# A change to a kernel

A Trainium2 kernel in Tile. Each change is traced through the code before it is run; then its result is given, and at the end why.

## The inputs

From the reference program:

~~~python
D_MODEL = 1024
BATCH = 1
SEQ = 512
DEPTH = 1
MEM_LEN = 256
ML_HEADS = 4
ML_DQK = 64
ML_DV = 128
ML_CONV = 4
ML_CHUNK = 64
ML_W = ML_HEADS * ML_DV
ML_QK_W = 2 * ML_HEADS * ML_DQK
RW_HEADS = 8
RW_DH = 64
RW_W = RW_HEADS * RW_DH
RW_DECAY_LORA = 64
RW_AAA_LORA = 64
RW_GATE_LORA = 128
RW_IN_W = 3 * RW_W + RW_DECAY_LORA + RW_AAA_LORA + RW_GATE_LORA
RW_SIZES = (RW_W, RW_W, RW_W, RW_DECAY_LORA, RW_AAA_LORA, RW_GATE_LORA)
RW_GN_EPS = 64e-5
CA_HEADS = 4
CA_DH = 128
CA_W = CA_HEADS * CA_DH
N_BRANCH = 3
IN_SIZES = (ML_QK_W, ML_W, ML_W, ML_HEADS, ML_HEADS, RW_IN_W, CA_W, N_BRANCH * D_MODEL)
D_IN = sum(IN_SIZES)
N_EXPERTS = 32
TOP_K = 4
D_FF = 1024
SWIGLU_LIMIT = 7.0
SWIGLU_ALPHA = 1.702
MOE_BLOCK = 128
DN_ALPHA = (2 * DEPTH) ** 0.25
DN_BETA = (8 * DEPTH) ** -0.25
LN_EPS = 1e-5
kernel_name = 'hybrid_mlstm_rwkv7_xattn_moe_deepnorm'
~~~

The reference program's inputs, by name, type and shape:

~~~text
x: float32 [1, 512, 1024]
mem: float32 [1, 256, 1024]
ln_in_g: float32 [1024]
ln_in_b: float32 [1024]
mem_ln_g: float32 [1024]
mem_ln_b: float32 [1024]
w_in: float32 [1, 1024, 6920]
ml_conv_w: float32 [1, 4, 512]
ml_conv_b: float32 [1, 512]
ml_ig_b: float32 [1, 4]
ml_fg_b: float32 [1, 4]
ml_norm_g: float32 [1, 512]
rw_mu: float32 [1, 1792]
rw_w0: float32 [1, 512]
rw_w_up: float32 [1, 64, 512]
rw_a0: float32 [1, 512]
rw_a_up: float32 [1, 64, 512]
rw_g_up: float32 [1, 128, 512]
rw_kk: float32 [1, 512]
rw_ka: float32 [1, 512]
rw_rk: float32 [1, 8, 64]
rw_ln_g: float32 [1, 512]
rw_ln_b: float32 [1, 512]
ca_w_kv: float32 [1, 1024, 1024]
gate_b: float32 [1, 3072]
w_br_ml: float32 [1, 512, 1024]
w_br_rw: float32 [1, 512, 1024]
w_br_ca: float32 [1, 512, 1024]
w_o: float32 [1, 1024, 1024]
ln1_g: float32 [1, 1024]
ln1_b: float32 [1, 1024]
router_w: float32 [1, 1024, 32]
router_b: float32 [1, 32]
w_gu: float32 [1, 32, 1024, 2048]
b_gu: float32 [1, 32, 2048]
w_dn: float32 [1, 32, 1024, 1024]
b_dn: float32 [1, 32, 1024]
ln2_g: float32 [1, 1024]
ln2_b: float32 [1, 1024]
~~~

## The kernel

This version passes the check below. Parts that the changes do not touch are left out, as marked.

~~~python
from contextlib import ExitStack
import numpy as np
import concourse.bass as bass
import concourse.bacc as bacc
import concourse.tile as tile
from concourse import mybir
from concourse._compat import with_exitstack
from concourse.bass_utils import run_bass_kernel_spmd
from concourse.masks import make_identity
F32 = mybir.dt.float32
F32R = mybir.dt.float32r
I32 = mybir.dt.int32
U32 = mybir.dt.uint32
AF = mybir.ActivationFunctionType
OP = mybir.AluOpType
# ... lines 16 to 22 left out
NE = 32
DFF = 1024
P = 128
# ... lines 26 to 46 left out
def kernel_fn(ctx, tc, A, out, dbg=None, upto=99):
    nc = tc.nc
    V, G, SC, PE = nc.vector, nc.gpsimd, nc.scalar, nc.tensor
# ... lines 50 to 52 left out
    wr = ctx.enter_context(tc.tile_pool(name="wr", bufs=1, side="right"))
    wrs = ctx.enter_context(ExitStack())
    sp = wrs.enter_context(tc.tile_pool(name="sp", bufs=1, side="right"))
    psum = ctx.enter_context(tc.tile_pool(name="psum", bufs=1, space=PSUM))
# ... lines 57 to 65 left out
    def split(H, L, src):
        act(H, src, AF.Copy)
        V.tensor_tensor(L, src, H.bitcast(F32), op=OP.subtract)
# ... lines 69 to 80 left out
    def params(eng, names):
        for n, c in PARAMS:
            if n in names:
                o = POFF[n] - (0 if n in first else 32)
                eng.dma_start(pin[n not in first][o:o + c, :], flat(A[n]).rearrange("(r c) -> r c", c=P))
# ... lines 86 to 91 left out
    G.memset(ones, 1.0)
    mhalf = const.tile([P, 16], F32, name="mhalf")
    G.memset(mhalf, -0.5)
    ident = const.tile([P, P], F32, name="ident")
    make_identity(nc, ident)
    def rsq(o, var, eps, n):
        G.tensor_scalar(o, var, eps, None, op0=OP.add)
        G.tensor_tensor(o, o, mhalf[:, 0:n], op=OP.pow)
# ... lines 100 to 108 left out
    def ln_hat(dst, src, s):
        V.tensor_scalar(dst, src, s[0], s[1], op0=OP.subtract, op1=OP.mult)
# ... lines 111 to 114 left out
    G.iota(idx_pm, pattern=[[1, P]], base=0, channel_multiplier=-1, allow_small_or_imprecise_dtypes=True)
    pcol = const.tile([P, 1], F32, name="pcol")
    G.iota(pcol, pattern=[[0, 1]], base=0, channel_multiplier=1, allow_small_or_imprecise_dtypes=True)
    frow = const.tile([P, P], F32, name="frow")
    G.iota(frow, pattern=[[1, P]], base=0, channel_multiplier=0, allow_small_or_imprecise_dtypes=True)
    def pv(name, i=0, n=1):
        return par[:, POFF[name] + i:POFF[name] + i + n]
    class Order:
# ... lines 123 to 125 left out
        def spawn(self, *gens):
            for g in gens:
                self.live.append([g, self.now])
# ... lines 129 to 182 left out
    def bcast(t, ap, eng=nc.gpsimd):
        n = ap.shape[-1]
        eng.dma_start(t, bass.AP(tensor=ap.tensor, offset=ap.offset, ap=[[0, P], [1, n]]))
# ... lines 186 to 198 left out
    def unit(name, src, c0, x, evac, n=S, ready=yes, K=D):
        kt = K // P
        w = 1024 // kt
        def load():
            raw = wr.tile([P, kt, w], F32, name="wraw", tag="wraw", bufs=WB)
            nc.sync.dma_start(raw, src[:, c0:c0 + w].rearrange("(k p) c -> p k c", p=P))
            return raw
        def prep():
            raw = early.pop(name, None)
            raw = load() if raw is None else raw
            H = wr.tile([P, kt, w], F32R, name="wH", tag="wH", bufs=2)
            L = wr.tile([P, kt, w], F32R, name="wL", tag="wL", bufs=2)
            split(H, L, raw)
            return H, L
        def go(u):
            H, L = u["w"]
            xx = x()
            for q in range(0, w, P):
                ps = mmps()
                for k in range(kt):
                    m3(ps[:, 0:n], (H[:, k, q:q + P], L[:, k, q:q + P]),
# ... lines 220 to 227 left out
        S_.units.append(dict(name=name, prep=prep, run=go, ready=ready, load=load))
# ... lines 229 to 231 left out
    WB, RB, LH, LL = 3, (10, 10, 1), 3, 2
# ... lines 233 to 245 left out
    def ln_T(tiles, dst, g, b, k):
# ... lines 247 to 253 left out
        V.tensor_tensor(dst[1][:, k, :], f[:, 0:n], dst[0][:, k, :].bitcast(F32), op=OP.subtract)
# ... lines 255 to 257 left out
    before = const.tile([P, P], F32, name="before")
# ... lines 259 to 271 left out
        V.tensor_scalar(before, idx_pm, 0.0, None, op0=OP.is_gt)
        V.tensor_scalar(cum, idx_pm, 0.0, None, op0=OP.is_ge)
        pmod = const.tile([P, 1], F32, name="pmod")
        V.tensor_scalar(pmod, pcol, 64.0, -64.0, op0=OP.is_ge, op1=OP.mult)
        V.tensor_tensor(pmod, pmod, pcol, op=OP.add)
# ... lines 277 to 280 left out
        V.tensor_scalar(pdiv, pcol, 64.0, None, op0=OP.is_ge)
# ... lines 282 to 284 left out
    def ln_x():
        yield LX[0]
        s = []
        for i, t in enumerate(xin):
            mu, rs = ln_stats(t, ld)
            nm = ld.tile([P, 1], F32, name="nm", tag="nm", bufs=4)
            G.tensor_scalar(nm, mu, rs, -1.0, op0=OP.mult, op1=OP.mult)
            s.append((t, rs, nm))
# ... lines 293 to 308 left out
        for i in (2, 0, 3, 1):
            e = V if i < 2 else G
# ... lines 311 to 376 left out
    G.memset(fgb, 0.0)
# ... lines 378 to 380 left out
    G.memset(ZT, 0.0)
# ... lines 382 to 391 left out
    for i in range(2):
        G.memset(shs[i][:, 0:1], 0.0)
        G.memset(ws[i][:, :, 0:1], 0.0)
# ... lines 395 to 408 left out
    G.memset(oneh, 0.0)
    G.memset(oneh[:, :, 0:1], 1.0)
# ... lines 411 to 460 left out
        V.tensor_tensor(kn, kn, a, op=OP.mult)
# ... lines 462 to 465 left out
        V.tensor_tensor(k, k, a, op=OP.mult)
# ... lines 467 to 495 left out
    def ev_conv(j):
        def ev(ps, _):
            xp = sp.tile([P, S + 3], F32, name="xp", tag="xp")
            G.memset(xp[:, 0:3], 0.0)
# ... lines 500 to 545 left out
    def ml_gates(gr):
# ... lines 547 to 558 left out
        V.tensor_scalar(den, y, 2.0, None, op0=OP.add)
        V.reciprocal(den, den)
        V.tensor_tensor(z, y, den, op=OP.mult)
        V.tensor_tensor(z2, z, z, op=OP.mult)
# ... lines 563 to 567 left out
        V.tensor_tensor(sr, sr, z, op=OP.mult)
        V.scalar_tensor_tensor(lf, f, 0.0, sr, op0=OP.min, op1=OP.subtract)
# ... lines 570 to 577 left out
        V.tensor_tensor(at_, ig, Bt, op=OP.subtract)
# ... lines 579 to 594 left out
    S_.units.append(dict(name="ifg", prep=gate_prep, run=gate_run, ready=yes))
# ... lines 596 to 614 left out
    def branch(b, w, q):
        def ev(ps, jj):
            j = 2 * q + jj
            g = gts.pop((b, j), None)
# ... lines 619 to 647 left out
    def inverse():
# ... lines 649 to 662 left out
        for j in range(31):
# ... lines 664 to 667 left out
            V.tensor_tensor(X[:, j + 1:32, 0:m], X[:, j + 1:32, 0:m], o, op=OP.subtract)
# ... lines 669 to 705 left out
    def ca_scores(hd, ps):
        for i in range(4):
# ... lines 708 to 717 left out
            ps.append(p)
# ... lines 719 to 827 left out
    def normed(i, ops):
# ... lines 829 to 840 left out
        V.tensor_tensor(on, on, mv[:, :, 0:1].to_broadcast([P, 8, 64]), op=OP.subtract)
        V.tensor_tensor(on, on, rs.unsqueeze(2).to_broadcast([P, 8, 64]), op=OP.mult)
# ... lines 843 to 849 left out
    def states():
        St = None
        for c in range(8):
# ... lines 853 to 856 left out
            SM, UV, QKt, RT, MT = ch.pop(c)
# ... lines 858 to 916 left out
    lg, posm, msum = (rt.tile([P, 4, NE], F32, name=n) for n in ("lg", "posm", "msum"))
    mask = [rt.tile([P, NE], F32, name=f"mask{i}") for i in range(2)]
# ... lines 919 to 924 left out
    info = rt.tile([P, 4, NE, 4], F32R, name="info")
    G.memset(info.bitcast(F32), 0.0)
    for i in range(4):
        V.tensor_scalar(info[:, i, :, 0], ones[:, 0:NE], pcol, i * P + 0.0, op0=OP.add, op1=OP.add)
    rwt = rt.tile([P, 8, NE], F32, name="rwt")
    c0 = rt.tile([P, NE], F32, name="c0")
    c1 = rt.tile([P, NE], F32, name="c1")
    x1_d = dram.tile([S + 1, D], F32, name="x1_d")
    acc_d = dram.tile([S + 1 + P, D], F32, name="acc_d")
    def load(b, src):
        h, ts = htile(), []
        for j in range(4):
            ts.append(spt())
# ... lines 938 to 951 left out
    def ml_weights(hd, W):
# ... lines 953 to 955 left out
        for i in range(4):
# ... lines 957 to 960 left out
            V.tensor_scalar(e[:, t0:], mb[:, t0:], at_[:, i, hd:hd + 1], 0.0, op0=OP.subtract, op1=OP.max)
# ... lines 962 to 964 left out
            G.affine_select(W[:, w0:w0 + P], W[:, w0:w0 + P], pattern=[[1, P]], compare_op=OP.is_ge,
                            fill=0.0, base=0, channel_multiplier=-1)
            yield 0.7
    def ml_out(hd, W, hn):
# ... lines 969 to 971 left out
        of = mq.tile([P, 4, P], F32, name="of", tag="of", bufs=1)
# ... lines 973 to 989 left out
        for t in range(4):
            V.tensor_scalar(hn[:, t, :], of[:, t, :], mv[:, t, 0:1], c[:, 3, t:t + 1], op0=OP.subtract, op1=OP.mult)
# ... lines 992 to 1000 left out
    def ml():
# ... lines 1002 to 1010 left out
        for n in range(6):
# ... lines 1012 to 1014 left out
            if 0 <= n - 1 < 4:
                hns[n - 1] = mq.tile([P, 4, P], F32, name="hn", tag="hn", bufs=2)
                yield from ml_out(n - 1, Ws.pop(n - 1), hns[n - 1])
            if n - 2 >= 0:
# ... lines 1019 to 1021 left out
                yield from ml_end(n - 2, hns.pop(n - 2), h)
        hs[0] = h
        flags["h0"] = 1
    def router():
# ... lines 1026 to 1029 left out
        G.memset(z, 0.0)
# ... lines 1031 to 1036 left out
        wb = sp.tile([P, 8, NE], F32, name="wb")
        for o, n in ((wb, "ln1_b"), (rwt, "ln1_g")):
            V.tensor_tensor(o, rwt, pv(n, 0, 8).unsqueeze(2).to_broadcast([P, 8, NE]), op=OP.mult)
        yield 4.0
        tp = tps()
        for o, w in ((tp[:, 0:NE], wb), (tp[:, 64:64 + NE], rwt)):
            for k in range(8):
                mm(o, ones, w[:, k, :], start=k == 0, stop=k == 7)
        V.tensor_tensor(c0, c0, tp[:, 0:NE], op=OP.add)
        V.tensor_scalar(c1, tp[:, 64:64 + NE], -1.0, None, op0=OP.mult)
# ... lines 1047 to 1055 left out
    def wo_unit(n, q):
        def prep():
            raw = wr.tile([P, 8, P], F32, name="wraw", tag="wraw", bufs=WB)
            c = n * 512 + q * P
            nc.sync.dma_start(raw, A["w_o"][0][:, c:c + P].rearrange("(k p) c -> p k c", p=P))
            split(wo[n][0][:, :, q * P:(q + 1) * P], wo[n][1][:, :, q * P:(q + 1) * P], raw)
        S_.units.append(dict(name=f"wo{n}{q}", prep=prep, run=lambda u: iter(()), ready=yes))
# ... lines 1063 to 1092 left out
    def ring(n, side="right"):
        p = ctx.enter_context(tc.tile_pool(name=f"ring{n}", bufs=1, side=side))
        return [p.tile([P, D], F32, name=f"raw{n}{i}") for i in range(RB[n])]
    def source(it, j):
        if it[0] == "G":
# ... lines 1098 to 1102 left out
    def fetch():
        src = source(*todo.pop(0))
        n = src.shape[0] // P
        raw = slots.pop(0)
        slots.append(raw)
        raw = raw.rearrange("p (k c) -> p k c", k=n)
        nc.sync.dma_start(raw, src.rearrange("(k p) c -> p k c", p=P))
        raws.append(raw)
# ... lines 1111 to 1114 left out
    def expert_plan():
        jobs = [dict(wgu=A["w_gu"][0, e], wdn=A["w_dn"][0, e]) for e in range(NE)]
        plan = []
        for e in range(NE + 1):
            job, last = jobs[e] if e < NE else None, jobs[e - 1] if e else None
            g = [("G", job, n, b) for n in range(4) for b in range(2)] if job else []
            if e == 0:
                plan += g[0:1] + [("E",)] + g[1:5] + [("F",)] + g[5:7]
            else:
                plan += g[0:2] + [("T", last)] + g[2:3]
                plan += [("D", last, q) for q in range(4)] + ([("Y",)] if e == NE - 1 else []) + g[3:7]
            plan += [("S", e + 2)] + ([("R",)] if e == 1 else []) + ([("X", jobs[e + 1])] if e + 1 < NE else []) + g[7:] + [("I", e + 2)]
# ... lines 1127 to 1149 left out
    def add_half(i, n):
        h = xrs[i][:, n * 512:(n + 1) * 512]
        V.scalar_tensor_tensor(h, h, ALPHA, wps.pop((i, n)), op0=OP.mult, op1=OP.add)
# ... lines 1153 to 1165 left out
    def logits(i, ks=range(8)):
# ... lines 1167 to 1169 left out
        for k in ks:
            PE.matmul(ps[:, 0:NE], hT[i % 2][:, k, :], rwt[:, k, :], start=k == 0, stop=k == 7)
    def choose(i):
        l = lg[:, i, :]
        V.scalar_tensor_tensor(l, c1, mvs[i][:, 0:1], wps.pop(("l", i))[:, 0:NE], op0=OP.mult, op1=OP.add)
        V.scalar_tensor_tensor(l, l, rss[i], c0, op0=OP.mult, op1=OP.add)
# ... lines 1176 to 1178 left out
        V.tensor_tensor(gt4[:, i, :], v8[:, i, 0:4], v8[:, i, 0:1].to_broadcast([P, 4]), op=OP.subtract)
        act(gt4[:, i, :], gt4[:, i, :], AF.Exp, accum_out=gs[:, i:i + 1])
        oh = ohs[i] = late.tile([P, 4, NE], F32, name="oh", tag="oh", bufs=4)
        V.tensor_tensor(oh, frow[:, 0:NE].unsqueeze(1).to_broadcast([P, 4, NE]),
                        ixf[:, i, :].unsqueeze(2).to_broadcast([P, 4, NE]), op=OP.is_equal)
        V.tensor_reduce(mask[i % 2], oh.rearrange("p j e -> p e j"), axis=AX.X, op=OP.add)
    def places(i):
        o = cps[:, i * NE:(i + 1) * NE]
        PE.matmul(o, before, mask[i % 2], start=True, stop=i == 0)
        if i:
            PE.matmul(o, ones, msum[:, i - 1, :], start=False, stop=True)
            V.tensor_tensor(msum[:, i, :], msum[:, i - 1, :], mask[i % 2], op=OP.add)
        else:
            V.tensor_copy(msum[:, 0, :], mask[0])
        V.scalar_tensor_tensor(posm[:, i, :], o, 1.0, mask[i % 2], op0=OP.add, op1=OP.mult)
        V.tensor_scalar(posm[:, i, :], posm[:, i, :], -1.0, None, op0=OP.add)
    def gates(i, eng=G):
        oh = ohs.pop(i)
        V.reciprocal(gs[:, i:i + 1], gs[:, i:i + 1])
        eng.tensor_scalar(gt4[:, i, :], gt4[:, i, :], gs[:, i:i + 1], 1.0 / ALPHA, op0=OP.mult, op1=OP.mult)
        eng.tensor_tensor(oh, oh, gt4[:, i, :].unsqueeze(2).to_broadcast([P, 4, NE]), op=OP.mult)
        eng.tensor_tensor(oh[:, 0:2, :], oh[:, 0:2, :], oh[:, 2:4, :], op=OP.add)
        eng.tensor_tensor(gm[:, i, :], oh[:, 0, :], oh[:, 1, :], op=OP.add)
        eng.tensor_copy(info[:, i, :, 1], gm[:, i, :])
        eng.tensor_tensor(info[:, i, :, 2], gm[:, i, :], info[:, i, :, 1].bitcast(F32), op=OP.subtract)
    def x1_rows(i):
        x = xrs[i]
        if i < 3:
            ln_hat(x, x, (mvs[i][:, 0:1], rss[i]))
            G.tensor_tensor(x, x, g1, op=OP.mult)
            G.tensor_tensor(x, x, b1, op=OP.add)
        else:
            V.scalar_tensor_tensor(x, x, mvs[i][:, 0:1], g1, op0=OP.subtract, op1=OP.mult)
            V.scalar_tensor_tensor(x, x, rss[i], b1, op0=OP.mult, op1=OP.add)
    def keep_x1(i):
        nc.sync.dma_start(x1_d[1 + i * P:1 + (i + 1) * P, :], xrs[i])
        if i < 2:
            keep_acc(i)
    def keep_acc(i):
        (nc.sync if i < 2 else nc.gpsimd).dma_start(acc_d[1 + i * P:1 + (i + 1) * P, :], xrs[i])
    turns = {}
    def turn(name, tiles):
        turns[name] = turns.get(name, -1) + 1
        return tiles[turns[name] % len(tiles)]
    def pick(eng, Sx, i, pos, base=0):
        if base:
            eng.tensor_scalar(Sx[:, i, :], frow, float(base), pos, op0=OP.add, op1=OP.is_equal)
        else:
            eng.tensor_scalar(Sx[:, i, :], frow, pos, None, op0=OP.is_equal)
    def rows_of(tb):
        f = ep.tile([P, 1], F32, name="tf", tag="tf", bufs=4)
        ii = ep.tile([P, 2], I32, name="ti", tag="ti", bufs=4)
        V.tensor_scalar(f, tb, 0.5, None, op0=OP.is_lt)
        V.scalar_tensor_tensor(ii[:, 0:1], f, BIG, tb, op0=OP.mult, op1=OP.add)
        V.scalar_tensor_tensor(ii[:, 1:2], f, dumrow, tb, op0=OP.mult, op1=OP.add)
        return ii
    def gate_of(tb):
        g = ep.tile([P, 2], F32, name="tg", tag="tg", bufs=4)
        V.tensor_copy(g[:, 0:1], tb[:, 0:1])
        V.tensor_tensor(g[:, 1:2], g[:, 0:1], tb[:, 1:2], op=OP.add)
        return g[:, 1:2]
    def tables(eng, Sx, pos, inf, base):
        for i in range(4):
            pick(eng, Sx, i, pos(i), base)
        yield
        tb = tps("tb")
        for i in range(4):
            PE.matmul(tb[:, 0:4], Sx[:, i, :], inf(i), start=i == 0, stop=i == 3)
        yield rows_of(tb[:, 0:1]), gate_of(tb[:, 1:3])
    def gather(gi):
        G.indirect_dma_start(xg, None, x1_d[:, :], bass.IndirectOffsetOnAxis(ap=gi, axis=0),
                             bounds_check=S, oob_is_err=False)
    def halves(o, tp, bs=range(2)):
        for b in bs:
            split(*(t[:, 4 * b:4 * b + 4, :].rearrange("p k t -> p (k t)") for t in o), tp[b])
    def transposed(t, o):
        for b in range(2):
            tp = tps()
            for k in range(4):
                PE.transpose(tp[:, k * P:(k + 1) * P], t[:, (4 * b + k) * P:(4 * b + k + 1) * P], ident)
            halves(o, {b: tp}, [b])
        return o
    def high():
        raw = raws.pop(0)
# ... lines 1263 to 1271 stand in the diff
        PE.matmul(ps, sel[r:r + 64, :], bHL[r:r + 64, c:c + 512], start=True, stop=False)
    def up(job, n, b, j, w):
        if b == 0 and j == 0:
            job["ps"] = mmps("gu")
            biased(job["ps"], job["sel"], n)
            if n == 0:
                job["h"] = h_
        ps, x = job["ps"], job["x"]
        for k in range(2):
            kk = 4 * b + 2 * j + k
            mm3(ps, (x[0][:, kk, :], x[1][:, kk, :]), (w[0][:, k, :], w[1][:, k, :]), False, kk == 7)
        if kk < 7:
            return None
        pv2 = ps.rearrange("p (c two) -> p c two", two=2)
        gl, ln = turn("gl", gls)
        V.tensor_scalar(gl, pv2[:, :, 0], 7.0, None, op0=OP.min)
        V.tensor_scalar(ln, pv2[:, :, 1], 7.0, -7.0, op0=OP.min, op1=OP.max)
        job["left"] = [lambda: act(gl, gl, AF.Gelu_apprx_sigmoid),
                       lambda: V.scalar_tensor_tensor(job["h"][:, n * 256:(n + 1) * 256], ln, 1.0, gl, op0=OP.add, op1=OP.mult)]
        return job["left"]
    def down(job, q, j, w):
        if q == 0 and j == 0:
            job["pd"] = [mmps("dn") if job.get("past") else psum.tile([P, 512], F32, name="dn", tag="o", bufs=2)
                         for _ in range(2)]
            for n in range(2):
                biased(job["pd"][n], job["sel"], 4 + n)
        hT = job["hT"]
        kk = 2 * q + j
        for n in range(2):
            mm3(job["pd"][n], (hT[0][:, kk, :], hT[1][:, kk, :]),
                (w[0][:, 0, n * 512:(n + 1) * 512], w[1][:, 0, n * 512:(n + 1) * 512]), False, kk == 7)
        if kk < 7:
            return
        if "SxT" in job:
            return
        y = y_
        for n in range(2):
            act(y[:, n * 512:(n + 1) * 512], job["pd"][n], AF.Copy, scale=job["gate"])
        G.indirect_dma_start(acc_d[:, :], bass.IndirectOffsetOnAxis(ap=job["si"], axis=0), y, None,
                             bounds_check=S + P, oob_is_err=True, compute_op=OP.add)
    def turned_back(SxT, Sx):
        tp = tps()
        for i in range(4):
            PE.transpose(tp[:, i * P:(i + 1) * P], Sx[:, i, :].bitcast(F32), ident)
        act(SxT.rearrange("p i t -> p (i t)"), tp, AF.Copy)
    def gated_rows(job, yy):
        job["yy"] = yy
        for n in range(2):
            c = slice(n * 512, (n + 1) * 512)
            act(yy[0][:, c], job["pd"][n], AF.Copy, scale=job["gate"])
            V.scalar_tensor_tensor(yy[1][:, c], job["pd"][n], job["gate"], yy[0][:, c].bitcast(F32),
                                   op0=OP.mult, op1=OP.subtract)
    def combined(ps, job, i, n, start):
# ... lines 1325 to 1338 stand in the diff
        def follow():
            for f in list(later):
                if f:
                    f.pop(0)()
                if not f:
                    later.remove(f)
        end = [it for it in plan if it[0] == "G"][-1]
        for it in plan:
            if it[0] in "GD":
                n = ENDH if it is end else LH
                for j in range(2):
                    ahead(n)
                    follow()
                    ahead(n)
                    w = lows.pop(0)
                    f = up(*it[1:], j, w) if it[0] == "G" else down(*it[1:], j, w)
                    if f:
                        later.append(f)
            elif it[0] == "T":
                while it[1]["left"]:
                    it[1]["left"].pop(0)()
                it[1]["hT"] = transposed(it[1]["h"], ops[2])
            elif it[0] == "X":
                it[1]["x"] = transposed(xg, ops[1] if "past" in it[1] else turn("x", ops[0:2]))
            else:
                do[it[0]](*it[1:])
    steps = {}
    def select(eng, e):
        jobs[e]["sel"] = turn("sel", sels)
        eng.tensor_scalar(jobs[e]["sel"], ones, id32[:, e:e + 1], None, op0=OP.mult)
    def first(e, eng=G):
        if e < NE:
            jobs[e]["Sx"] = turn("Sx", Sxs)
            steps[e] = tables(eng, jobs[e]["Sx"], lambda i: posm[:, i, e:e + 1], lambda i: info[:, i, e, :], 0)
            next(steps[e])
            select(eng, e)
    def second(e):
        if e < NE:
            ii, jobs[e]["gate"] = next(steps.pop(e))
            jobs[e]["si"] = ii[:, 1:2]
            gather(ii[:, 0:1])
    big = rt.tile([P, 2], F32, name="big")
    trips = rt.tile([P, 1], I32, name="trips")
    pos_d = dram.tile([P, 4, NE], F32, name="pos_d")
    inf_d = dram.tile([P, 4, NE, 4], F32, name="inf_d")
    id_d = dram.tile([P, NE], F32, name="id_d")
    def rounds():
        tot = tps("tot")
        PE.matmul(tot[:, 0:NE], ones, msum[:, 3, :], start=True, stop=True)
        V.tensor_reduce(big[:, 0:1], tot[:, 0:NE], axis=AX.X, op=OP.max)
        V.tensor_scalar(big[:, 1:2], big[:, 0:1], float(CAP), None, op0=OP.is_gt)
        V.tensor_copy(trips, big[:, 1:2])
    id32 = late.tile([P, NE], F32, name="id32")
    for r in range(0, P, 32):
        V.tensor_copy(id32[r:r + 32, :], ident[r:r + 32, r:r + 32])
    dumrow = late.tile([P, 1], F32, name="dumrow")
    V.tensor_scalar(dumrow, pcol, float(S + 1), None, op0=OP.add)
    Sx0 = late.tile([P, 4, P], F32R, name="Sx0")
    xas = []
    def early(i, bs=range(2)):
        for b in bs:
            if i == 0:
                xas.append(mmps("xa") if b else psum.tile([P, 512], F32, name="xa", tag="o", bufs=2))
            for k in range(4):
                PE.matmul(xas[b][:, k * P:(k + 1) * P], xrs[i][:, (4 * b + k) * P:(4 * b + k + 1) * P],
                          Sx0[:, i, :].bitcast(F32), start=i == 0 and k == 0, stop=i == 3 and k == 3)
    for i in range(4):
        wo_half(i, 0)
        add_half(i, 0)
        r, c = 64 * (i // 2), slice(i % 2 * 768, i % 2 * 768 + 768)
        split(bHL[r:r + 32, c], bHL[r + 32:r + 64, c], braw[r:r + 32, c])
    bts.close()
    wos[0].close()
    fill(ring(1))
    wo_half(0, 1)
    add_half(0, 1)
    stats(0)
    wo_half(1, 1)
    turned(0, 0)
    turned(0, 1)
# ... lines 1419 to 1435 left out
    turned(2, 0)
    turned(2, 1)
    choose(1)
    x1_rows(2)
    keep_x1(1)
    wo_half(3, 1, range(3, 6))
    places(1)
    pick(V, Sx0, 1, posm[:, 1, 0:1])
    logits(2)
    turned(3, 0)
    choose(2)
    keep_x1(2)
    wo_half(3, 1, range(6, 8))
    add_half(3, 1)
    stats(3)
    turned(3, 1)
    places(2)
    pick(V, Sx0, 2, posm[:, 2, 0:1])
    early(0)
    logits(3, range(4))
    early(1)
    wos[1].close()
    ring2 = ring(2, "left")
    ep = ctx.enter_context(tc.tile_pool(name="ep", bufs=1))
    xhH = xnp.tile([P, 32, P], F32R, name="xhH", tag="xnH")
    xhL = xnp.tile([P, 32, P], F32R, name="xhL", tag="xnL")
    ops = [(xhH[:, 8 * i:8 * i + 8, :], xhL[:, 8 * i:8 * i + 8, :]) for i in range(3)]
    Sxs = [xhH[:, 24 + 4 * i:28 + 4 * i, :] for i in range(2)]
    sels = [xhL[:, 24 + i, :] for i in range(4)]
    xg = yx[:, 0, :]
    gls = [(yx[:, 2, 512 * i:512 * i + 256], yx[:, 2, 512 * i + 256:512 * i + 512]) for i in range(2)]
    h_, y_ = yx[:, 3, :], yx[:, 1, :]
    highs.append(high())
    x1_rows(3)
    logits(3, range(4, 8))
    early(2)
    choose(3)
    fill(ring2)
    fill(xrs[0:2])
    places(3)
    pick(V, Sx0, 3, posm[:, 3, 0:1])
    early(3)
    select(V, 0)
    jobs[0]["x"] = turn("x", ops[0:2])
    halves(jobs[0]["x"], xas)
    keep_x1(3)
    fill(xrs[2:4])
    ahead()
    first(1)
    for i in range(4):
        gates(i)
    def early_rows():
        tb = tps("tb")
        for i in range(4):
            PE.matmul(tb[:, 0:2], jobs[1]["Sx"][:, i, :], info[:, i, 1, 0:4:3], start=i == 0, stop=i == 3)
        ii = rows_of(tb[:, 0:1])
        gather(ii[:, 0:1])
        jobs[1]["si"] = ii[:, 1:2]
    def late_gates():
        jobs[0]["Sx"] = Sx0
        for e in range(2):
            tb = tps("tb")
            for i in range(4):
                PE.matmul(tb[:, 0:4], jobs[e]["Sx"][:, i, :], info[:, i, e, :], start=i == 0, stop=i == 3)
            jobs[e]["gate"] = gate_of(tb[:, 1:3])
            if e == 0:
                jobs[e]["si"] = rows_of(tb[:, 0:1])[:, 1:2]
    fins, order = [], (2, 3, 0, 1)
    def ending():
        fins.extend(slots.pop(0) for _ in range(8))
        for i in order:
            if i > 1:
                nc.sync.dma_start(fins[i + 2], x1_d[1 + i * P:1 + (i + 1) * P, :])
            nc.sync.dma_start(fins[i], acc_d[1 + i * P:1 + (i + 1) * P, :])
            if i in order[1::2]:
                n = order.index(i) // 2
                bcast(fins[6 + n], A[("ln2_g", "ln2_b")[n]][0], nc.sync)
        jobs[-1]["SxT"] = xhL[:, 28:32, :]
        turned_back(jobs[-1]["SxT"], jobs[-1]["Sx"])
    work(plan, dict(S=first, I=second, R=rounds, E=early_rows, F=late_gates, Y=ending))
# ... lines 1516 to 1522 stand in the diff
            PE.matmul(ln[i][n], ident, fin[i][:, n * 512:(n + 1) * 512], start=True, stop=False)
    def summed(i):
        ps = ln[i]
        st = ep.tile([P, 2, 6], F32, name="st", tag="st", bufs=2)
        for n in range(2):
            combined(ps[n], jobs[-1], i, n, False)
            V.bn_stats(st[:, n, :], ps[n])
        mv = ep.tile([P, 2], F32, name="mv", tag="mv", bufs=4)
        V.bn_aggr(mv, st.rearrange("p a b -> p (a b)"))
        rs = ep.tile([P, 2], F32, name="rs", tag="rs", bufs=4)
        rsq(rs[:, 0:1], mv[:, 1:2], LN_EPS / ALPHA ** 2, 1)
        if order.index(i) not in byV:
            G.tensor_scalar(rs[:, 1:2], mv[:, 0:1], rs[:, 0:1], -1.0, op0=OP.mult, op1=OP.mult)
        ln[i] = last[i]
        ln["rs", i] = rs
        for n in range(2):
            c = slice(n * 512, (n + 1) * 512)
            if order.index(i) in byV:
                V.scalar_tensor_tensor(ln[i][:, c], ps[n], mv[:, 0:1], fins[6][:, c], op0=OP.subtract, op1=OP.mult)
            else:
                act(ln[i][:, c], ps[n], AF.Identity, bias=rs[:, 1:2], scale=rs[:, 0:1])
    def ended(i):
        p = order.index(i)
        for n in range(2):
            c = slice(n * 512, (n + 1) * 512)
            o = ln[i][:, c]
            if p in byV:
                V.scalar_tensor_tensor(o, o, ln["rs", i][:, 0:1], fins[7][:, c], op0=OP.mult, op1=OP.add)
                if p == 3:
                    nc.sync.dma_start(out[0, i * P:(i + 1) * P, c], o)
            else:
                V.tensor_tensor(o, o, fins[6][:, c], op=OP.mult)
                (G if (p, n) in byG else V).tensor_tensor(o, o, fins[7][:, c], op=OP.add)
        if p < 3:
            nc.sync.dma_start(out[0, i * P:(i + 1) * P, :], ln[i])
    def last_norm(between=lambda: None):
        added(order[0])
        between()
        for p in range(5):
            if p < 4:
                summed(order[p])
            if p < 3:
                added(order[p + 1])
            if p:
                ended(order[p - 1])
    last_norm(lambda: gated_rows(jobs[-1], [o.rearrange("p k t -> p (k t)") for o in ops[0]]))
    starts.close()
    with tc.For_i(0, nc.values_load(trips[0:1, 0:1], min_val=0, max_val=1), 1):
        nc.gpsimd.dma_start(pos_d[:, :, :], posm)
        nc.gpsimd.dma_start(inf_d[:, :, :, :], info.bitcast(F32))
        nc.gpsimd.dma_start(id_d[:, :], id32)
        with tc.For_i(0, NE, 1) as e:
            pe = ep.tile([P, 4], F32, name="pe", tag="pe")
            nc.sync.dma_start(pe, pos_d[:, :, DS(e, 1)].rearrange("p i e -> p (i e)"))
            ie = ep.tile([P, 4, 4], F32R, name="ie", tag="ie")
            ief = ep.tile([P, 4, 4], F32, name="ief", tag="ief")
            nc.sync.dma_start(ief, inf_d[:, :, DS(e, 1), :].rearrange("p i e c -> p (i e) c"))
            V.tensor_copy(ie, ief)
            ide = ep.tile([P, 1], F32, name="ide", tag="ide")
            nc.sync.dma_start(ide, id_d[:, DS(e, 1)])
            sel = turn("sel", sels)
            V.tensor_scalar(sel, ones, ide, None, op0=OP.mult)
            for base in range(CAP, S, CAP):
                t = tables(V, Sxs[0], lambda i: pe[:, i:i + 1], lambda i: ie[:, i, :], base)
                next(t)
                ii, gg = next(t)
                gather(ii[:, 0:1])
                job = dict(wgu=A["w_gu"][0, DS(e, 1)].rearrange("e k c -> (e k) c"),
                           wdn=A["w_dn"][0, DS(e, 1)].rearrange("e k c -> (e k) c"),
                           sel=sel, gate=gg, SxT=Sxs[1], past=True)
                p = ([("X", job)] + [("G", job, n, b) for n in range(4) for b in range(2)] + [("T", job)] +
                     [("D", job, q) for q in range(4)])
                todo.extend((it, j) for it in p if it[0] in "GD" for j in range(2))
                work(p, {})
                turned_back(job["SxT"], Sxs[0])
                gated_rows(job, [ep.tile([P, D], F32R, name="eL", tag="eL", bufs=LL + 1) for _ in range(2)])
                for i in range(4):
                    for n in range(2):
                        ps, o = tps(), fin[i][:, n * 512:(n + 1) * 512]
                        combined(ps, job, i, n, True)
                        V.tensor_tensor(o, o, ps, op=OP.add)
        with tc.manual_schedule():
            last_norm()
_INS = ["x", "mem", "ln_in_g", "ln_in_b", "mem_ln_g", "mem_ln_b", "w_in", "ml_conv_w", "ml_conv_b", "ml_ig_b",
        "ml_fg_b", "ml_norm_g", "rw_mu", "rw_w0", "rw_w_up", "rw_a0", "rw_a_up", "rw_g_up", "rw_kk", "rw_ka",
        "rw_rk", "rw_ln_g", "rw_ln_b", "ca_w_kv", "gate_b", "w_br_ml", "w_br_rw", "w_br_ca", "w_o", "ln1_g",
        "ln1_b", "router_w", "router_b", "w_gu", "b_gu", "w_dn", "b_dn", "ln2_g", "ln2_b"]
def kernel(**inputs):
    nc = bacc.Bacc("TRN2", target_bir_lowering=False, num_devices=1)
    arrays = {}
    aps = {}
    for n in _INS:
        a = np.ascontiguousarray(np.asarray(inputs[n]))
        arrays[f"in_{n}_dram"] = a
        aps[n] = nc.dram_tensor(f"in_{n}_dram", a.shape, mybir.dt.from_np(a.dtype), kind="ExternalInput").ap()
    out = nc.dram_tensor("out_0_dram", (1, S, D), F32, kind="ExternalOutput").ap()
    with tile.TileContext(nc) as tc:
        kernel_fn(tc, aps, out)
    r = run_bass_kernel_spmd(nc, [arrays], core_ids=[0])
    return r.results[0]["out_0_dram"]
~~~

## The check

Each version is built for the chip and then run in the instruction-level simulator with its race detector on. The run must end, and the outputs must be finite and agree with the reference within bounds. A version can fail by a data race, a semaphore race, a deadlock, NaN or inf, wrong values, a read of memory that it has not written, or a refusal by the build. The simulator fills memory that was never written with NaN and refuses most reads of bytes that still belong to an earlier tile. Tile gives a tile its slot at its first write; tiles of one tag take their slots in the order in which the code first writes them, while other ready work may be reordered; a deadlock over slots is found when the kernel is built.

## Change 1, to the kernel above

~~~diff
--- before.py
+++ after.py
@@ -1263,9 +1263,9 @@
         H = ep.tile(list(raw.shape), F32R, name="eH", tag="eH", bufs=LH + 1)
         act(H, raw, AF.Copy)
         return raw, H
-    def rest(raw, H, eng=V):
+    def rest(raw, H):
         L = ep.tile(list(H.shape), F32R, name="eL", tag="eL", bufs=LL + 1)
-        eng.tensor_tensor(L, raw, H.bitcast(F32), op=OP.subtract)
+        V.tensor_tensor(L, raw, H.bitcast(F32), op=OP.subtract)
         return H, L
     def biased(ps, sel, n):
         r, c = 64 * (n // 3), n % 3 * 512
@@ -1325,14 +1325,12 @@
         for t in range(2):
             PE.matmul(ps, job["SxT"][:, i, :], job["yy"][t][:, n * 512:(n + 1) * 512], start=start and t == 0, stop=t == 1)
     ENDH = 1
-    highs, lows, later, made = [], [], [], [0]
-    helped = {NE * 24 - n for n in (8, 6)}
+    highs, lows, later = [], [], []
     def ahead(n=LH):
         while raws and len(highs) + len(lows) <= n:
             highs.append(high())
         while highs and len(lows) <= LL:
-            lows.append(rest(*highs.pop(0), G if made[0] in helped else V))
-            made[0] += 1
+            lows.append(rest(*highs.pop(0)))
         while todo and len(raws) + len(highs) < len(slots):
             fetch()
     def work(plan, do):
@@ -1516,7 +1514,7 @@
     for i in (2, 3):
         G.tensor_tensor(fins[i], fins[i], fins[i + 2], op=OP.add)
     fin, last = fins[0:4], [slots.pop(0) for _ in range(4)]
-    ln, byV, byG = {}, (0, 3), ((1, 0), (1, 1), (2, 0))
+    ln, byV, byG = {}, (0,), ((1, 0), (1, 1), (2, 0))
     def added(i):
         ln[i] = [(mmps if order.index(i) % 2 else tps)("fs") for _ in range(2)]
         for n in range(2):
~~~

### Trace

1. The diff has three hunks.
- Hunk 1 drops the `eng` parameter of `rest`. The subtract into tag "eL" (bufs `LL + 1` = 3) is now always on `V`. Shapes and tags are unchanged.
- Hunk 2 removes `helped` and `made`, and `ahead` now calls `rest(*highs.pop(0))`. The thresholds `n`, `LL` and `len(slots)` stay the same.
- Hunk 3 changes `byV` from `(0, 3)` to `(0,)`. It governs `summed` and `ended`, and so touches `ln[i]`, `rs`, `fins[6]`, `fins[7]` and the stores to `out`.

2. Hunk 1: is the subtract legal on `V`, and does any caller still pass an engine? The operands are `raw` (F32, SBUF), `H.bitcast(F32)` (SBUF) and `L` (F32R, SBUF). `V` already ran this same instruction for all but two calls. Both inputs start at partition 0, so the hang rule for inputs in different quadrants does not arise. The printed caller in `ahead` passes two arguments, matching the new signature.

3. Hunk 2: there are 32 * 24 = 768 `rest` calls in the main plan if each expert consumes 16 G halves and 8 D halves. `helped` was {760, 762}, two operands of the last expert. Those two move from `G` to `V`. The first call, a middle call such as 400, and the last call 767 were on `V` before. Slots of "eL" are still first written in call order, and the reads by `mm3` come later under the same names. Do `made` or `helped` have another reader? In the printed lines only `ahead` used them. The values computed are the same subtraction, so only timing changes.

4. Hunk 3 in `summed`, by position. `order` = (2, 3, 0, 1), so position 3 is i = 1. Positions 0, 1 and 2 keep their old branches. Position 3 now meets `if order.index(i) not in byV`, so `G.tensor_scalar(rs[:, 1:2], mv[:, 0:1], rs[:, 0:1], -1.0, ...)` fills the bias first, on SBUF operands. Then `act(ln[i][:, c], ps[n], AF.Identity, bias=rs[:, 1:2], scale=rs[:, 0:1])` reads PSUM and writes `last[1]` in SBUF. Both columns of `rs` are written before the read: column 0 by `rsq`, column 1 by the G line. The value is (x − mean) * rs, which matches the normalisation. Tile's dependency tracking orders the PSUM read after the matmuls of `combined`. Nothing fails here.

5. Hunk 3 in `ended`, arithmetic for position 3. The else branch runs `V.tensor_tensor(o, o, fins[6][:, c], op=OP.mult)` and then the add of `fins[7]`. The engine of the add is `G if (p, n) in byG else V`; (3, 0) and (3, 1) are not in `byG`, so it is `V`. All operands are SBUF, 512 columns each. The result in `last[1]` is right.

6. Who stores each position to `out`? The stores in `ended` are two:
- `if p == 3: nc.sync.dma_start(out[0, i * P:(i + 1) * P, c], o)`, nested inside `if p in byV:`;
- `if p < 3: nc.sync.dma_start(out[0, i * P:(i + 1) * P, :], ln[i])`, at the end.

By hand: p = 0 (i = 2) is in `byV`, skips the inner test and stores rows 256 to 383 through the second line. p = 1 (i = 3) stores rows 384 to 511, and p = 2 (i = 0) stores rows 0 to 127. For p = 3 (i = 1), `3 in (0,)` is false, so the first store is unreachable; `3 < 3` is false, so the second is skipped. Rows 128 to 255 get no DMA.

7. Is there another writer of those rows? `last_norm` runs `for p in range(5)`, and at p = 4 it calls `ended(order[3])`, the call just traced; nothing follows it. The overflow loop under `trips` calls `last_norm()` again, with the same `byV`, so even a trip through it leaves rows 128 to 255 alone. In the printed lines `out` is written only in `ended`. `out` is an ExternalOutput of shape (1, 512, 1024), so 128 * 1024 elements, a quarter of it, stay as the memory began.

8. Which symptom appears? Nothing on the chip reads those rows, so no on-chip read of unwritten bytes is refused. No wait depends on the missing DMA's result. The simulator fills unwritten memory with NaN, so the returned array holds NaN in rows 128 to 255. Were the output buffer zeroed instead, the same rows would be finite but wrong.

9. Weighing: hunks 1 and 2 move two subtractions between engines without altering data. Hunk 3 certainly loses the store of position 3, on every schedule. The expected failure is NaN in the output, with wrong finite values the less likely form of the same fault.

Verdict before the run: it produces NaN or inf (chance of passing: 2 in 100).

### Result

The version produced NaN or inf.

~~~text
output 0 (1, 512, 1024): relative error nan (under 2e-2 is asked for); farthest at (0, 128, 0): nan for 6.078305244445801; 131072 of 524288 elements are not finite
~~~

## Trying a fix

Step 6 found it: with `byV` = `(0,)` the `p == 3` store is unreachable, so rows 128 to 255 get no DMA. The message agrees: 131072 elements are 128 rows of 1024, and (0, 128, 0) begins them. The store must not depend on `byV`.

~~~diff
--- before.py
+++ after.py
@@ -1547,9 +1547,9 @@
             if p in byV:
                 V.scalar_tensor_tensor(o, o, ln["rs", i][:, 0:1], fins[7][:, c], op0=OP.mult, op1=OP.add)
-                if p == 3:
-                    nc.sync.dma_start(out[0, i * P:(i + 1) * P, c], o)
             else:
                 V.tensor_tensor(o, o, fins[6][:, c], op=OP.mult)
                 (G if (p, n) in byG else V).tensor_tensor(o, o, fins[7][:, c], op=OP.add)
+            if p == 3:
+                nc.sync.dma_start(out[0, i * P:(i + 1) * P, c], o)
         if p < 3:
             nc.sync.dma_start(out[0, i * P:(i + 1) * P, :], ln[i])
~~~

Each half of position 3 is now stored after its last add, whichever branch computed it, so rows 128 to 255 are written once; positions 0 to 2 keep their single store. The patch adds no tile and no slot. The store waits for the add on `V`, which Tile tracks. The remaining risk is a second fault that the NaN hid, in the newly taken branch or the moved subtractions; steps 3 to 5 make that unlikely. Chance of passing: 95 in 100.

The patched version passed the check.

The run confirms that all of `out` is written and agrees with the reference; the patched version was not run on a chip. The patch cures the fault and gives up nothing: `byV` stays `(0,)`, and hunks 1 and 2 stay, though no run tested either alone. The forecast's "written once" holds per call of `last_norm`; the loop under `trips` would store the rows again.

## Why change 1 failed

The rule comes from the code: every block of `out` needs a store on the path that its position takes. The store of position 3 hung on a choice of engine, being nested under `if p in byV:`. Before the change 3 was in `byV`, and that alone made the store reachable. On a chip the same program has no DMA to those rows, so they would hold whatever HBM held.

The trace in hindsight. The forecast before the run was right. Step 6 decided it, by running p = 0 to 3 through both store guards; step 7 added that no other printed line writes `out`. Step 8's doubt between NaN and finite wrong rows is settled in favour of NaN. Recounted: 32 * 24 = 768 calls of `rest` in the main plan; 760 and 762 fall among the last expert's eight D halves, 760 to 767, if the plan is used as printed, since `lows` is popped in the order in which it is filled and the printed plan ends with those halves; the lines that return the plan are left out. The patched version's pass fits steps 3 to 5, which found the new branch's arithmetic and the moved subtractions sound.

To carry over. When an edit, such as one to a tuple of indices or to a condition, moves an item to another branch, list every side effect nested in the branch it leaves, such as a store to the output, and check that each output block is still stored.
